# A change to a kernel

A Trainium2 kernel in raw Bass. Each change is traced through the code before it is run; then its result is given, and at the end why.

## The inputs

From the reference program:

~~~python
D_MODEL = 1024
BATCH = 1
SEQ = 512
DEPTH = 2
DEC_BATCH = 1
DEC_SEQ = 64
PAST_LEN = 512
F32 = jnp.float32
CHUNK = 64
N_EVEN = (DEPTH + 1) // 2
N_ODD = DEPTH // 2
EPS = 1e-6
A_HEADS = 4
A_DK = D_MODEL // A_HEADS
A_DV = D_MODEL // A_HEADS
A_QK = A_HEADS * A_DK
A_W = A_HEADS * A_DV
B_HEADS = 4
B_DK = D_MODEL // B_HEADS
B_DV = D_MODEL // B_HEADS
B_QK = B_HEADS * B_DK
B_W = B_HEADS * B_DV
ROPE_BASE = 10000.0
C_HEADS = 4
C_DK = D_MODEL // 2 // C_HEADS
C_DV = D_MODEL // C_HEADS
C_QK = C_HEADS * C_DK
C_W = C_HEADS * C_DV
C_RANK = 16
C_TAU = 16.0
D_DK = 128
D_DV = 128
D_HEADS = D_MODEL // D_DK
D_QK = D_HEADS * D_DK
D_W = D_HEADS * D_DV
CONV_W = 4
CONV_CH = 2 * D_QK + D_W
EVEN_IN = 2 * A_QK + 2 * A_W + 2 * B_QK + B_W + A_W + B_W + 2 * A_HEADS
ODD_IN = 2 * C_QK + C_W + C_RANK + 2 * D_QK + D_W + 2 * D_HEADS + C_W + D_W
kernel_name = 'hybrid_stream_mlstm_ret_gla_gdn'
~~~

The reference program's inputs, by name, type and shape:

~~~text
x_prompt: float32 [1, 512, 1024]
x_sample: float32 [1, 64, 1024]
c_prompt: float32 [1, 1024]
c_sample: float32 [1, 1024]
state_mlstm_C: float32 [1, 1, 4, 256, 256]
state_mlstm_n: float32 [1, 1, 4, 256]
state_mlstm_m: float32 [1, 1, 4]
state_ret: float32 [1, 1, 4, 256, 256]
state_gla: float32 [1, 1, 4, 128, 256]
state_gdn: float32 [1, 1, 8, 128, 128]
cache_gdn_conv: float32 [1, 1, 3, 3072]
w_ada: float32 [2, 1024, 3072]
b_ada: float32 [2, 3072]
g_pre: float32 [2, 1024]
g_post: float32 [2, 1024]
w_in_even: float32 [1, 1024, 9224]
b_if_even: float32 [1, 8]
g_head_even: float32 [1, 2048]
w_out_even: float32 [1, 2048, 1024]
w_in_odd: float32 [1, 1024, 7200]
w_a2: float32 [1, 16, 512]
b_a2: float32 [1, 512]
conv_w: float32 [1, 4, 3072]
a_log: float32 [1, 8]
dt_bias: float32 [1, 8]
g_head_odd: float32 [1, 2048]
w_out_odd: float32 [1, 2048, 1024]
~~~

## The kernel

This version passes the check below. Parts that the changes do not touch are left out, as marked.

~~~python
from contextlib import ExitStack
import numpy as np
import concourse.bass as bass
from concourse import mybir
F32 = mybir.dt.float32
F32R = mybir.dt.float32r
U32 = mybir.dt.uint32
ACT = mybir.ActivationFunctionType
ALU = mybir.AluOpType
AX = mybir.AxisListType
P = 128
D = 1024
# ... lines 13 to 17 left out
T = PT + 1
PAD = 2
EPS = 1e-6
NEG = -1e30
EVEN_H, GLA_H, GDN_H = 4, 4, 8
# ... lines 23 to 62 left out
        self.sem, self.per, self.first = sem, per, first
    def done(self, turn, k):
        return self.sem, turn * self.per + (self.first + k + 1)
# ... lines 66 to 138 left out
class Front:
    def __init__(self, nc, ph, M, IN, ada_at):
# ... lines 141 to 155 left out
        self.ss, self.ms, self.rs = sb("x_ss", [P, T]), sb("x_ms", [P, T]), sb("x_rs", [P, T])
# ... lines 157 to 191 left out
    def act(self, act, high_qk):
# ... lines 193 to 209 left out
        for t in range(T):
# ... lines 211 to 214 left out
            act.activation(self.junk[0:R, :], self.x[0:R, t, :], ACT.Square, accum_out=self.ss[0:R, t:t + 1]).then_inc(self.sq.sem, 1)
# ... lines 216 to 241 left out
    def pool(self, pool):
# ... lines 243 to 245 left out
        for t in range(T):
            R = rows(t)
            pool.wait_ge(*self.sq.done(0, t))
            pool.tensor_scalar(self.ms[0:R, t:t + 1], self.ss[0:R, t:t + 1], 1.0 / D, EPS, ALU.mult, ALU.add).then_inc(self.mean.sem, 1)
            pool.wait_ge(*self.mean.done(0, t))
            pool.tensor_tensor(self.rs[0:R, t:t + 1], self.ms[0:R, t:t + 1], M.c("half", R), ALU.pow).then_inc(self.rstd.sem, 1)
# ... lines 252 to 366 left out
class MemoryGates:
    def __init__(self, ph, M, IN, OUT, front):
# ... lines 369 to 375 left out
        self.loaded, self.taken, self.cleared = s("gate_rows_loaded", 16 * 3), s("gate_rows_taken", 4), s("gate_cleared", 2)
        self.S = {n: s("gate_ls_" + n) for n in ("abs", "exp", "plus", "log")}
# ... lines 378 to 409 left out
    def dve_abs(self, dve):
        dve.memset(self.mprev[:, 0:1], 0.0).then_inc(self.cleared.sem, 1)
        dve.memset(self.col[:], 0.0).then_inc(self.cleared.sem, 1)
# ... lines 413 to 433 left out
    def dve_rows(self, dve):
# ... lines 435 to 437 left out
        dve.wait_ge(*self.cleared.done(0, 0))
# ... lines 439 to 465 left out
    def dve_columns(self, dve):
        M, H, bank, col, bro, arg = self.M, EVEN_H, self.M["ps"][5], self.col, self.bro, self.arg
        dve.wait_ge(*self.cols_psum.done(0, 0))
        dve.wait_ge(*self.cleared.done(0, 1))
# ... lines 470 to 579 left out
class DeltaGates:
    def __init__(self, nc, ph, M, IN):
        sb, sig, H = ph.sb, ph.counter, GDN_H
# ... lines 583 to 589 left out
        (self.taken, self.abs_ready, self.exp_ready, self.exp_a, self.plus_ready, self.log_ready, self.rows_ready, self.cols_psum,
         self.args_ready, self.exps, self.beta, self.cleared) = (OneShot(nc, ph, "gate_" + n) for n in (
# ... lines 592 to 603 left out
    def dve_abs(self, dve):
        gi = self.gi[:]
        dve.wait_ge(self.taken.sem, 1)
        dve.memset(self.col[:], 0.0).then_inc(self.cleared.sem, 1)
# ... lines 608 to 649 left out
    def dve_columns(self, dve):
        M, H, bank, col, bro, arg = self.M, self.H, self.M["ps"][5], self.col, self.bro, self.arg
        dve.wait_ge(self.cols_psum.sem, 1)
        dve.wait_ge(self.cleared.sem, 1)
# ... lines 654 to 673 left out
        self.sem = nc.alloc_semaphore(f"{ph.name}_{name}")
        ph.counters.append(self)
def heads(nc, M, IN, OUT, kind):
# ... lines 677 to 695 left out
    with Phase(nc, M, {"A": "mlstm", "B": "retention", "C": "gla"}[kind], first=1) as ph:
        sb, sig = ph.sb, ph.counter
# ... lines 698 to 732 left out
        if kind == "A":
            E, arg = sb("E", [P, P]), sb("E_arg", [P, P])
            logit_ready, decay_ready = sig("logit_ready", T), sig("decay_ready", T)
# ... lines 736 to 739 left out
        if kind == "C":
# ... lines 741 to 746 left out
            wal = sig("w_a2_loaded", 16)
            Lg = {n: sig("ls_" + n) for n in ("abs", "exp", "plus", "log")}
            ls_psum, ls_copied = sig("ls_psum", 2), sig("ls_copied", 2)
            shifted, exps, eend_ready = sig("b_shifted"), sig("b_exps", 2), sig("block_exps")
            sc_ready, nS_ready = sig("state_scaled_ready", PT), led("state_new_ready", T)
        first = FirstLoads(ph, M, IN, {"A": "retention", "B": "output0", "C": "gdn"}[kind])
        NC = (NG + DV) // P
        after = {"A": (0, 2, 4, 5, 6, 7), "B": (0, 2, 4, 6), "C": (-1, -1, 0, 2)}[kind]
        wql = [sig(f"w_qk_loaded{i}", 16 * CT // 2) for i in range(2)]
        wvl = [sig(f"w_v_loaded{i}", 16 * len(range(i, NC, VS))) for i in range(VS)]
        qk_high, qk_low, v_high, v_low = sig("w_qk_split_high", CT), sig("w_qk_split_low", CT), sig("w_v_split_high", NC), led("w_v_split_low", NC)
        sl = sig("state_loaded", 32 if kind == "A" else 16)
        p_st, s_st = led("prompt_state_stored", 32 if kind == "A" else 16), led("sample_state_stored", 32 if kind == "A" else 16)
        qk_psum, qk_copied, qk_ready = sig("qk_psum", NP, lead=NP), led("qk_copied", NP), sig("qk_ready")
        filled, cleared = sig("filled"), sig("cleared", 2)
        gates_psum, tanh_done, scores_psum, scores_ready, nums_psum, squared, mean_ready, rstd_ready = (sig(n, T) for n in (
# ... lines 763 to 767 left out
        v_half, gates_half, gates_summed = sig("sample_v_half"), sig("sample_gates_half"), sig("sample_gates_summed")
        if kind == "A":
            den, hg_ready = sig("den_step", 4 * T), led("h_gated_ready", T)
        NL = {"A": 0, "B": 11, "C": 4}[kind]
        lk = sig("vector_step", NL)
# ... lines 773 to 806 left out
        with nc.Block() as block:
# ... lines 808 to 877 left out
            def _(pool):
# ... lines 879 to 881 left out
                with pool.Fori(0, H) as h:
                    for t in range(T):
# ... lines 884 to 886 left out
                        pool.tensor_scalar(sm[0:R, 4:5], sm[0:R, 3:4], ms_scale, EPS, ALU.mult, ALU.add).then_inc(mean_ready.sem, 1)
                        pool.wait_ge(*mean_ready.done(h, t))
                        pool.tensor_tensor(sm[0:R, 5:6], sm[0:R, 4:5], M.c("half", R), ALU.pow).then_inc(rstd_ready.sem, 1)
# ... lines 890 to 1156 left out
            def _(dve):
                dve.memset(v_sample[:], 0.0).then_inc(cleared.sem, 1)
                if kind != "A":
                    dve.memset(qk[:, :, TOK:], 0.0).then_inc(cleared.sem, 1)
                if kind == "A":
                    dve.memset(v[:, DV:NV], 1.0).then_inc(filled.sem, 1)
                    dve.wait_ge(*cleared.done(0, 0))
# ... lines 1164 to 1375 left out
                            if later and tt == PT - 1:
                                later.dve_take(dve, h)
                            for d in range(2):
                                last = dve.tensor_scalar(M["gT"][:, bass.ds(h * 2 + (g_row + d), 1), cols(tt)].rearrange("p a t -> p (a t)"),
                                                         PS[7][:, d * P:d * P + rows(tt)], M["vec"][:, bass.ds(h * 2 + (g_col + d), 1)],
                                                         None, ALU.mult)
                            last.then_inc(gT_copied.sem, 1)
                            if later and tt == PT - 1 and ahead is None:
                                later.dve_finish(dve, h)
                        if t in (1, 2):
                            low_qk(dve, ahead, t - 1)
                            if ahead is None and kind in "AC":
                                qk_slot_free(dve, H, t - 1)
                                first.dve_split(dve, qkl, qkh, t - 1)
                        if later and t == 0:
                            later_step(h)
                        if kind == "C" and gates and t < PT - 1:
                            (chain.dve_abs, chain.dve_plus, chain.dve_decay)[t](dve)
                        if kind == "C" and t < 2 and isinstance(h, int) and h == 1:
                            (chain.dve_rows, chain.dve_ends)[t](dve)
                    if kind != "C" or ahead is not None:
                        link.close()
                if kind == "A":
                    front.dve(dve, lambda ct: low_qk(dve, 0, ct))
                    dve.memset(qk[:, :, TOK:], 0.0).then_inc(cleared.sem, 1)
                elif kind == "B":
                    dve.sem_inc(qk_low.sem, 2)
                else:
                    for ct in range(2):
                        low_qk(dve, 0, ct)
                if lead:
                    turn(0, 1, True)
                if kind == "C":
                    turn(1, 2)
                    chain.dve_beta(dve)
                with dve.Fori(2 if kind == "C" else lead, H - 1) as h:
                    turn(h, h + 1)
                turn(H - 1, None)
def gdn_heads(nc, M, IN, OUT):
    H = GDN_H
    NL = len(LEVELS)
    W = 3 + SEQ + 3 + DEC
    C = W - 3
    S0 = SEQ + 3
    PS = M["ps"]
    w_in = IN["w_in_odd"][0].rearrange("(k p) n -> p k n", p=P)
    sec = [2 * D + RANK + i * D for i in range(3)] + [6 * D + RANK + 2 * H]
    TB = (4, 6, 2, 3, 5)
    LEVEL_FILL = ((38, 39, 40, 42, 43, 45), (45, 46, 47, 48, 49, 50), (50, 50, 51, 51, 52))
    END_FILL = ((52, 54, 55), (55, 57, 58), (58, 59, 60), (60, 61, 62), (62, 63, 64))
    def conv_cols(t):
        return slice(t * P, (t + 1) * P) if t < PT else slice(S0, S0 + DEC + PAD)
    with Phase(nc, M, "gdn", first=1) as ph:
        sb, sig = ph.sb, ph.counter
        place = M["x"][:].rearrange("p t d -> p (t d)")
        wraw = place[:, 0:4 * D].rearrange("p (a k c) -> p a k c", a=4, k=KT)
        wh, wl = M["w_high"], M["w_low"]
        pj, cvs, thc = sb("pre_conv", [P, 3, W]), sb("conv", [P, 3, C + PAD]), sb("tanh_conv", [P, 3, C])
        cv = cvs[:, :, 0:C]
        tk = sb("qkv_tokens", [P, T, 3, P])
        sqs = thc[:].rearrange("p a b -> p (a b)")[:, 0:T * 2 * P].rearrange("p (t a d) -> p t a d", t=T, a=2)
        kn, qn, kbe, kg, bv = (sb(n, [P, T, P]) for n in ("k_norm", "q_norm", "k_beta_decay", "k_end", "v_beta"))
        ss, ms, rn, mh = (sb(n, [P, T, 2]) for n in ("ss2", "ms2", "rn2", "minus_half"))
        sc = sb("scales", [P, 4, T])
        kT, qT = sb("kT", [P, TOK + PAD]), sb("qT", [P, TOK + PAD])
        E = sb("E", [P, 2, TOK])
        AT, atT = sb("AT", [P, TOK]), sb("attnT", [P, TOK + PAD])
        XX, Q = sb("X_and_XT", [P, 2, TOK + PAD]), sb("Q", [P, TOK + PAD])
        X, XT = XX[:, 0, :], XX[:, 1, :]
        wN = Q
        ML = sb("A_level", [P, 2, TOK + PAD])
        u, o_a, o_even, o_odd, g, sqj = (place[:, 4 * D + i * P:4 * D + (i + 1) * P] for i in range(6))
        o = (o_even, o_odd)
        zr, tz = (x[:].rearrange("p t d -> p (t d)")[:, 0:TOK] for x in (kn, qn))
        zs = sb("z_silu", [P, TOK])
        sm = sb("small", [P, 2, 4])
        St = [M["gates"][:, 0, i * P:(i + 1) * P] for i in range(2)]
        newc = M["gates"][:, 1, 0:144].rearrange("p (i c) -> p i c", i=2)
        cr = pj[0:72, 0, 0:2 * P].rearrange("p (i c) -> p i c", i=2)
        names = {"w_loaded0": 16, "w_loaded1": 16, "w_loaded2": 16, "w_loaded3": 16, "state_loaded": 16, "prompt_stored": 16,
# ... lines 1456 to 1462 stand in the diff
                 "YY_psum": 2 * NL, "XT_ready": 2 * NL, "X_psum": 2 * (NL - 1), "X_copied": 2 * (NL - 1), "sample_XT": 1, "w_psum": 1, "w_copied": 1, "kv_scaled": 1, "kg_scaled": 1, "bv_scaled": 1,
                 "u_psum": T, "u_copied": T, "o_psum": T, "o_copied": T, "o_ready": PT, "squared": T, "mean_ready": T, "rstd_ready": T,
                 "state_psum": T, "state_ready": T, "g_ready": T, "gT_psum": T, "gT_copied": T}
        names.update({"w_split_high": 4, "w_split_low": 4})
        led = {n: 1 for n in (
            "proj_copied", "cache_saved", "z_ready", "ss_ready", "tok_psum", "kq_psum", "attn_ready", "kv_scaled", "kg_scaled", "prompt_stored",
            "sample_stored", "state_ready", "u_copied", "o_psum", "o_copied", "o_ready", "g_ready", "gT_psum")}
# ... lines 1470 to 1476 stand in the diff
        def stationary(x, t):
            n = array_rows(t)
            return x[0:n, t * P:t * P + n]
        def moving(x, t):
            return x[0:array_rows(t), t * P:t * P + rows(t)]
        def bank(n, t, width=DEC):
            return PS[n[0]][:, t * P:(t + 1) * P] if t < PT else PS[5][0:DEC + PAD, n[1]:n[1] + width]
        def blocks(x):
            return x.rearrange("p (t c) -> p t c", t=PT)
        def each_block(c):
            return c.rearrange("p (a c) -> p a c", a=1).broadcast_to([P, PT, P])
        N, Z, Y = Q, X, XT
        def group(i, sample=True):
            return ((0, 1), (2, 3) + ((PT,) if sample else ()))[i]
        def even_bank(t, n=DEC, width=DEC):
            return PS[2 + 4 * (t // 2)][:, t % 2 * P:(t % 2 + 1) * P] if t < PT else PS[6][0:n, 2 * P:2 * P + width]
        def odd_bank(t, n=DEC):
            return PS[3 + t // 2][:, t % 2 * P:(t % 2 + 1) * P] if t < PT else PS[5][0:n, 0:DEC]
        def half(i):
            return slice(2 * i * P, 2 * (i + 1) * P)
        def project(pe, h, a, b):
            for i in range(a, b) if h is not None else ():
                n, k = divmod(i, KT)
                ct, half = divmod(n, 2)
                if k == 0:
                    if half == 0:
                        pe.wait_ge(*s["w_split_low"].done(h, ct))
                    pe.wait_ge(*(s["proj_copied"].done(h, n - 2) if n >= 2 else s["proj_copied"].before(h, 0)))
                to = slice(half * HALF, (half + 1) * HALF)
                last = split_matmul(pe, PS[half][:, 0:HALF], (wh[:, ct % 2, k, :], wl[:, ct % 2, k, :]),
                                    (M["hT_high"][:, k, to], M["hT_low"][:, k, to]), k == 0, k == KT - 1)
                if k == KT - 1:
                    last.then_inc(s["proj_psum"].sem, 1)
        def slot_free(eng, h, ct):
            if ct >= 2:
                eng.wait_ge(*s["proj_psum"].done(h, 2 * (ct - 2) + 1))
            else:
                eng.wait_ge(*s["proj_psum"].done(h - 1, 2 * (ct + 2) + 1))
        def high(act, h, ct):
            if h is None:
                return
            act.wait_ge(*s[f"w_loaded{ct}"].done(h, 15))
            slot_free(act, h, ct)
            act.activation(wh[:, ct % 2], wraw[:, ct], ACT.Copy).then_inc(s["w_split_high"].sem, 1)
        def low(dve, h, ct):
            if h is None:
                return
            dve.wait_ge(*s["w_split_high"].done(h, ct))
            slot_free(dve, h, ct)
            dve.tensor_tensor(wl[:, ct % 2], wraw[:, ct], wh[:, ct % 2].bitcast(F32), ALU.subtract).then_inc(s["w_split_low"].sem, 1)
        def take_projection(act, h, n):
            if h is None:
                return
            ct, half = divmod(n, 2)
            if n == 0:
                act.wait_ge(*s["cache_saved"].before(h, 0))
            if n == 6:
                act.wait_ge(*s["z_ready"].before(h, 0))
                act.wait_ge(*s["kq_psum"].before(h, 0))
            act.wait_ge(*s["proj_psum"].done(h, n))
            if ct == 3:
                act.activation(zr[:, half * HALF:(half + 1) * HALF], PS[half][:, 0:HALF], ACT.Copy).then_inc(s["proj_copied"].sem, 1)
            elif half == 0:
                act.activation(pj[:, ct, 3:3 + HALF], PS[0][:, 0:HALF], ACT.Copy).then_inc(s["proj_copied"].sem, 1)
            else:
                act.activation(pj[:, ct, 3 + HALF:3 + SEQ], PS[1][:, 0:SEQ - HALF], ACT.Copy)
                act.activation(pj[:, ct, 6 + SEQ:W], PS[1][:, SEQ - HALF:HALF], ACT.Copy).then_inc(s["proj_copied"].sem, 1)
        def tanh_conv(act, h, ct):
            if h is None:
                return
            act.wait_ge(*s["conv_ready"].done(h, ct))
            if ct == 0:
                act.wait_ge(*s["ss_ready"].before(h, 0))
            act.activation(thc[:, ct, :], cv[:, ct, :], ACT.Tanh, scale=0.5).then_inc(s["tanh_conv"].sem, 1)
        def tanh_z(act, h):
            if h is None:
                return
            act.wait_ge(*s["proj_copied"].done(h, 7))
            act.activation(tz, zr, ACT.Tanh, scale=0.5).then_inc(s["tanh_z"].sem, 1)
        def convolve(dve, h, ct, j0=0, j1=4):
            if h is None:
                return
            if ct == 0 and j0 == 0:
                dve.wait_ge(*s["cache_saved"].before(h, 0))
                dve.wait_ge(*s["tok_psum"].before(h, 0))
# ... lines 1562 to 1595 left out
        def pe_turn(pe, h, ahead, previous):
# ... lines 1597 to 1599 left out
            def turn_tokens(t):
                for i in range(3):
                    last = pe.transpose(PS[TB[t]][0:array_rows(t), i * P:(i + 1) * P], cvs[:, i, conv_cols(t)], M.c("ident", P, P))
                last.then_inc(s["tok_psum"].sem, 1)
# ... lines 1604 to 1623 left out
            pe.wait_ge(*s["tok_copied"].done(h, T - 1))
# ... lines 1625 to 1686 left out
            pe.wait_ge(*s["kv_scaled"].done(h, 0))
            for t in range(T):
# ... lines 1689 to 1694 left out
                last = pe.matmul(out, kbe[0:array_rows(t), t, :], moving(XT, t), start=True, stop=True)
# ... lines 1696 to 1725 left out
        def act_turn(act, h, ahead, second):
            for t in range(T):
# ... lines 1728 to 1730 left out
                act.wait_ge(*s["tok_psum"].done(h, t))
                act.activation(tk[0:R, t, :, :], PS[TB[t]][0:R, 0:3 * P].rearrange("p (a d) -> p a d", a=3), ACT.Copy
                               ).then_inc(s["tok_copied"].sem, 1)
            act.wait_ge(*s["tok_copied"].done(h, T - 1))
            act.wait_ge(*s["silu_ready"].done(h, 2))
            act.activation(sqs, tk[:, :, 0:2, :], ACT.Square).then_inc(s["tok_squared"].sem, 1)
# ... lines 1737 to 1750 left out
            take_projection(act, ahead, 2)
            take_projection(act, ahead, 3)
            act.wait_ge(*s["X1_psum"].done(h, 0))
            act.activation(X[:, 0:SEQ], PS[4][:, :], ACT.Copy)
            act.activation(X[0:DEC, SEQ:TOK], PS[5][0:DEC, 0:DEC], ACT.Copy).then_inc(s["X1_copied"].sem, 1)
            for n in range(NL):
                for i in range(2):
                    act.wait_ge(*s["N_psum"].done(h, 2 * n + i))
                    last = act.activation(N[:, half(i)], PS[2 + 4 * i][:, 0:2 * P], ACT.Copy)
                    if i:
                        last = act.activation(N[0:DEC, SEQ:TOK], even_bank(PT), ACT.Copy)
                    last.then_inc(s["N_copied"].sem, 1)
                for i in range(2):
                    act.wait_ge(*s["Z_psum"].done(h, 2 * n + i))
                    last = act.activation(Z[:, half(i)], PS[3 + i][:, 0:2 * P], ACT.Copy)
                    if i and n < NL - 1:
                        last = act.activation(Z[0:DEC, SEQ:TOK], odd_bank(PT), ACT.Copy)
                    last.then_inc(s["Z_copied"].sem, 1)
                if n == 0:
                    high(act, ahead, 3)
                    take_projection(act, ahead, 4)
                    act.wait_ge(*s["scale_b"].done(h, 0))
                    for t in range(T):
                        R = rows(t)
                        last = act.activation(kg[0:R, t, :], tk[0:R, t, 1, :], ACT.Copy, scale=sc[0:R, 3, t:t + 1])
                    last.then_inc(s["kg_scaled"].sem, 1)
                elif n == 1:
                    tanh_conv(act, ahead, 0)
                    take_projection(act, ahead, 5)
                    for t in range(T):
                        R = rows(t)
                        last = act.activation(bv[0:R, t, :], tk[0:R, t, 2, :], ACT.Copy, scale=M["gcols"][0:R, 2, t, bass.ds(h, 1)])
                    last.then_inc(s["bv_scaled"].sem, 1)
                else:
                    tanh_conv(act, ahead, 1)
                    high(act, second, 0)
                for i in range(2) if n < NL - 1 else ():
                    act.wait_ge(*s["X_psum"].done(h, 2 * n + i))
                    last = act.activation(X[:, half(i)], PS[2 + 4 * i][:, 0:2 * P], ACT.Copy)
                    if i:
                        last = act.activation(X[0:DEC, SEQ:TOK], even_bank(PT), ACT.Copy)
                    last.then_inc(s["X_copied"].sem, 1)
            act.wait_ge(*s["w_psum"].done(h, 0))
            act.activation(wN[:, 0:SEQ], PS[2][:, :], ACT.Copy, scale=-1.0)
            act.activation(wN[:, SEQ:TOK], PS[5][:, 0:DEC], ACT.Copy, scale=-1.0).then_inc(s["w_copied"].sem, 1)
            for t in range(T):
                R = rows(t)
                act.wait_ge(*s["u_psum"].done(h, t))
                act.wait_ge(*s["o_psum"].before(h, t))
                act.activation(u[0:R, :], PS[6][0:R, 0:P], ACT.Copy).then_inc(s["u_copied"].sem, 1)
                act.wait_ge(*s["o_psum"].done(h, t))
                if t == 0:
                    act.wait_ge(*s["g_ready"].before(h, 0))
                elif t >= 2:
                    act.wait_ge(*s["o_ready"].done(h, t - 2))
                act.activation((o_a if t else o[0])[0:R, :], PS[7][0:R, P:2 * P], ACT.Copy).then_inc(s["o_copied"].sem, 1)
                act.wait_ge(*(s["o_ready"].done(h, t - 1) if t else s["o_copied"].done(h, t)))
                act.activation(sqj[0:R, :], o[t % 2][0:R, :], ACT.Square, accum_out=sm[0:R, t % 2, 0:1]).then_inc(s["squared"].sem, 1)
                if t == 0:
                    tanh_conv(act, ahead, 2)
                if t == 1:
                    take_projection(act, ahead, 6)
                if t == 4:
                    take_projection(act, ahead, 7)
                if t >= PT - 1:
                    i = t - PT + 1
                    act.wait_ge(*s["state_ready"].done(h, t))
                    act.dma_start(OUT[("pgdn", "sgdn")[i]][0, 0][bass.ds(h, 1)].rearrange("a p v -> p (a v)"), St[i][:]
                                  ).then_inc(s[("prompt_stored", "sample_stored")[i]].sem, 16)
        def dve_turn(dve, h, ahead, second):
            def norm(t):
                R = rows(t)
                dve.wait_ge(*s["rstd_ready"].done(h, t))
                dve.wait_ge(*s["gT_psum"].before(h, t))
                dve.tensor_scalar(g[0:R, :], o[t % 2][0:R, :], sm[0:R, t % 2, 2:3], None, ALU.mult).then_inc(s["g_ready"].sem, 1)
            def take_g(t):
                dve.wait_ge(*s["gT_psum"].done(h, t))
                dve.scalar_tensor_tensor(M["gT"][:, bass.ds(h + 8, 1), cols(t)].rearrange("p a t -> p (a t)"), gT_bank(t),
                                         M["vec"][:, bass.ds(h + 56, 1)], zs[:, cols(t)], ALU.mult, ALU.mult
                                         ).then_inc(s["gT_copied"].sem, 1)
# ... lines 1831 to 1844 stand in the diff
            def spread(x):
# ... lines 1846 to 1851 stand in the diff
                for t in range(T):
                    R = rows(t)
                    at = E[0:R, i, t * P:t * P + R]
# ... lines 1855 to 1860 stand in the diff
                    dve.wait_ge(*cacheT_psum.done(0, i))
                    dve.tensor_copy(cr[:, i, :], PS[i][0:72, 0:P]).then_inc(cacheT_copied.sem, 1)
            dve.wait_ge(*s["kk_psum"].done(h, 0))
            dve.wait_ge(*s["E_ready"].done(h, 1))
            dve.tensor_tensor(AT[:, 0:SEQ], PS[2][:, :], E[:, 1, 0:SEQ], ALU.mult)
            dve.tensor_tensor(AT[0:DEC, SEQ:TOK], PS[5][0:DEC, 0:DEC], E[0:DEC, 1, SEQ:TOK], ALU.mult).then_inc(s["A_ready"].sem, 1)
            dve.wait_ge(*s["A_ready"].done(h, 0))
            dve.tensor_tensor(blocks(Q[:, 0:SEQ]), blocks(AT[:, 0:SEQ]), each_block(M.c("levels")[:, 0:P]), ALU.mult)
            dve.tensor_tensor(tiles(Q, PT), tiles(AT, PT), M.c("levels", DEC)[:, 0:DEC], ALU.mult).then_inc(s["A1_ready"].sem, 1)
            dve.wait_ge(*s["A1_ready"].done(h, 0))
            dve.tensor_tensor(blocks(XT[:, 0:SEQ]), each_block(M.c("ident")), blocks(Q[:, 0:SEQ]), ALU.subtract)
# ... lines 1872 to 1881 stand in the diff
                    low(dve, ahead, 3)
                elif n == 2:
                    silu_conv(dve, ahead, 0)
                    dve.wait_ge(*s["Z_psum"].done(h, 2 * n + 1))
                    dve.tensor_tensor(XT[0:DEC, SEQ:TOK], XT[0:DEC, SEQ:TOK], odd_bank(PT), ALU.subtract).then_inc(s["sample_XT"].sem, 1)
                for i in range(2):
                    dve.wait_ge(*s["ZZ_psum"].done(h, 2 * n + i))
                    if n:
                        dve.wait_ge(*s["XT_ready"].done(h, 2 * (n - 1) + i))
                    last = dve.tensor_tensor(Y[:, half(i)], XT[:, half(i)], PS[2 + 4 * i][:, 0:2 * P], ALU.add)
                    if i and n < NL - 1:
                        last = dve.tensor_tensor(Y[0:DEC, SEQ:TOK], XT[0:DEC, SEQ:TOK], even_bank(PT), ALU.add)
                    last.then_inc(s["Y_ready"].sem, 1)
                for i in range(2):
                    dve.wait_ge(*s["YY_psum"].done(h, 2 * n + i))
                    dve.wait_ge(*s["Y_ready"].done(h, 2 * n + i))
                    last = dve.tensor_tensor(XT[:, half(i)], Y[:, half(i)], PS[3 + i][:, 0:2 * P], ALU.subtract)
                    if i and n < NL - 1:
                        last = dve.tensor_tensor(XT[0:DEC, SEQ:TOK], Y[0:DEC, SEQ:TOK], odd_bank(PT), ALU.subtract)
                    last.then_inc(s["XT_ready"].sem, 1)
            silu_conv(dve, ahead, 1)
            for t in range(T):
                R, S = rows(t), St[t // PT]
                if t == 0:
                    dve.wait_ge(*s["prompt_stored"].before(h, 0))
                if t == PT:
                    dve.wait_ge(*s["state_loaded"].done(h, 15))
                dve.wait_ge(*s["state_psum"].done(h, t))
                if t == 0:
                    dve.tensor_copy(S[:], PS[4][:, 0:P]).then_inc(s["state_ready"].sem, 1)
                else:
                    dve.wait_ge(*s["state_ready"].before(h, t))
                    dve.scalar_tensor_tensor(S[:], S[:], M["gcols"][:, 4, t, bass.ds(h, 1)], PS[4][:, 0:P], ALU.mult, ALU.add
                                             ).then_inc(s["state_ready"].sem, 1)
                dve.wait_ge(*s["o_copied"].done(h, t))
                if t:
                    if t >= 2:
                        dve.wait_ge(*s["g_ready"].done(h, t - 2))
                    dve.scalar_tensor_tensor(o[t % 2][0:R, :], PS[7][0:R, 0:P], M["gcols"][0:R, 0, t, bass.ds(h, 1)], o_a[0:R, :],
                                             ALU.mult, ALU.add).then_inc(s["o_ready"].sem, 1)
                    norm(t - 1)
                if t >= 2:
                    take_g(t - 2)
                if t == 0:
                    save_cache(dve, ahead)
                elif t == 1:
                    low(dve, second, 0)
                elif t == 2:
                    silu_conv(dve, ahead, 2)
            norm(T - 1)
# ... lines 1932 to 1942 stand in the diff
                    pool.wait_ge(*s["N_psum"].done(h, 2 * n - 3))
                lev = M.c("levels")[:, (n + 1) * P:(n + 2) * P]
                for t in range(T):
                    R = rows(t)
                    last = pool.tensor_tensor(tiles(ML[:, n % 2, :], t), tiles(AT, t), lev[0:R, 0:R], ALU.mult)
                last.then_inc(s["level_ready"].sem, 1)
            for t in range(T):
                R = rows(t)
                pool.wait_ge(*s["squared"].done(h, t))
                pool.sem_inc(M.passed, 1)
                pool.tensor_scalar(sm[0:R, t % 2, 1:2], sm[0:R, t % 2, 0:1], 1.0 / P, EPS, ALU.mult, ALU.add).then_inc(s["mean_ready"].sem, 1)
                pool.wait_ge(*s["mean_ready"].done(h, t))
                pool.tensor_tensor(sm[0:R, t % 2, 2:3], sm[0:R, t % 2, 1:2], M.c("half", R), ALU.pow).then_inc(s["rstd_ready"].sem, 1)
        with nc.Block() as block:
            @block.sync
            def _(sp):
                def load(h, ct):
                    sp.dma_start(wraw[:, ct], w_in[:, :, bass.ds(h * P + sec[ct], P)]).then_inc(s[f"w_loaded{ct}"].sem, 16)
                def load_G(h):
                    sp.wait_ge(*s["attn_ready"].before(h, 0))
                    sp.dma_start(E[:].rearrange("p i t -> p (i t)"), M["G_rows"][bass.ds(h, 1), :].broadcast_to([P, 2 * TOK])
                                 ).then_inc(s["G_loaded"].sem, 16)
                for ct in range(4):
                    sp.sem_inc(s[f"w_loaded{ct}"].sem, 16)
                with sp.Fori(1, H) as h:
                    for ct in range(4):
                        sp.wait_ge(*s["w_split_low"].done(h - 1, ct))
                        load(h, ct)
                    load_G(h - 1)
                sp.wait_ge(*s["w_split_low"].done(H - 1, 3))
                load_G(H - 1)
                first.start(sp)
                for i, name in enumerate(("pconv", "sconv")):
                    sp.wait_ge(*cacheT_copied.done(0, i))
                    sp.dma_start(OUT[name][0, 0].rearrange("r (c p) -> (r c) p", p=P), cr[:, i, :]).then_inc(cache_stored.sem, 16)
                sp.wait_ge(*s["prompt_stored"].before(H, 0))
                sp.wait_ge(*s["sample_stored"].before(H, 0))
                first.finish(sp)
                sp.wait_ge(*cache_stored.done(0, 31))
# ... lines 1982 to 1988 stand in the diff
            def _(pe):
                pe.wait_ge(M.first_psum, 4)
                pe.wait_ge(*s["proj_copied"].before(0, 0))
                pe.sem_inc(s["proj_psum"].sem, 2)
                project(pe, 0, 2 * KT, 8 * KT)
                pe_turn(pe, 0, 1, None)
                with pe.Fori(1, H - 1) as h:
                    pe_turn(pe, h, h + 1, h - 1)
                pe_turn(pe, H - 1, None, H - 2)
                turn_g(pe, H - 1, T - 2)
                turn_g(pe, H - 1, T - 1)
            @block.scalar
            def _(act):
                act.sem_inc(s["w_split_high"].sem, 2)
                for n in range(8):
                    take_projection(act, 0, n)
                    if n in (1, 3):
                        high(act, 0, n // 2 + 2)
                    if n == 5:
                        high(act, 1, 0)
                    if n in (3, 5, 7):
                        tanh_conv(act, 0, (n - 3) // 2)
                with act.Fori(0, H - 2) as h:
                    act_turn(act, h, h + 1, h + 2)
                act_turn(act, H - 2, H - 1, None)
                act_turn(act, H - 1, None, None)
            @block.vector
            def _(dve):
                dve.sem_inc(s["w_split_low"].sem, 2)
                dve.memset(pj[:, :, 0:3], 0.0).then_inc(cleared.sem, 1)
                for x in (cvs[:, :, C:C + PAD], kT[:, TOK:], qT[:, TOK:], XX[:, :, SEQ:], Q[:, SEQ:], ML[:, :, SEQ:], atT[:, SEQ:],
                          kg[:, PT, :], bv[:, PT, :]):
                    dve.memset(x, 0.0)
                for ct in range(3):
                    if ct < 2:
                        low(dve, 0, ct + 2)
                    convolve(dve, 0, ct)
                    if ct:
                        silu_conv(dve, 0, ct - 1)
                    else:
                        dve.memset(tk[:], 0.0)
                save_cache(dve, 0)
                silu_conv(dve, 0, 2)
                low(dve, 1, 0)
                with dve.Fori(0, H - 2) as h:
                    dve_turn(dve, h, h + 1, h + 2)
                dve_turn(dve, H - 2, H - 1, None)
                dve_turn(dve, H - 1, None, None)
def cacheT_of(M, h, ct):
    return M["cacheT"][:].rearrange("p (r c) -> p r c", r=3)[:, :, bass.ds(h + 8 * ct, 1)].rearrange("p r a -> p (r a)")
def new_cache_of(newc, i, h, ct):
    return newc[:, i, :].rearrange("p (r c) -> p r c", r=3)[:, :, bass.ds(h + 8 * ct, 1)].rearrange("p r a -> p (r a)")
def output(nc, M, IN, OUT, l):
    K, NQ = 16, D // QUARTER
    ORDER = (PT,) + tuple(range(PT))
    GROUPS = [(0, 2 * c, 2) for c in range(8)] + [(q, 4 * c, 4) for q in range(1, NQ) for c in range(4)]
    NORM = l == 0
    H = GDN_H
    RANKS, ALPHA, BETA = 0, 32, 64
    PS = M["ps"]
    def group(q, k):
        return k // 2 if q == 0 else 8 + 4 * (q - 1) + k // 4
    def g_group(pos, k):
        return 0 if pos == 0 else 1 + 2 * (pos - 1) + k // 8
    def step(q, pos):
        return T * q + pos
    with Phase(nc, M, f"output{l}") as ph:
        sb, sig = ph.sb, ph.counter
        gT, gh, gl, hT = M.gT[l], M.g_high[l], M.g_low[l], M.hT[1]
        pair = sb("sample_pair", [P, K, P], F32R)
        spare_at = nc.sbuf_base
        wt = sb("w_split", [P, 2, 2, K, QUARTER], F32R)
        raw = sb("w_raw", [P, 2, 4, QUARTER])
        first_w = M["x"][:].rearrange("p t d -> p (t d)")[:, 0:K * QUARTER].rearrange("p (k c) -> p k c", k=K)
        y = M["x"]
        spare = nc.alloc_sbuf_tensor_at(f"output{l}_spare", [P, 8 * D], F32, offset=spare_at)
        xs = spare[:, 0:3 * D].rearrange("p (a d) -> p a d", a=3)
        xn = spare[:, 3 * D:5 * D].rearrange("p (a d) -> p a d", a=2)
        ht = spare[:, 5 * D:7 * D].rearrange("p (a k t) -> p a k t", a=2, k=KT)
        gate = sb("gate", [P, 2, 2, QUARTER])
        sq, half = sb("squares", [P, QUARTER]), sb("sample_half", [DEC, QUARTER])
        ss = sb("ss", [P, T, NQ])
        tot, ms, rs, s2, m2, r2 = (sb(n, [P, T]) for n in ("ss_total", "ms", "rs", "x_ss", "x_ms", "x_rs"))
        w_loaded = [sig(f"w_loaded{i}", 16 * 6) for i in range(2)]
        gate_loaded = [sig(f"gate_loaded{i}", 64) for i in range(2)]
        w_hi, w_lo, g_hi, g_lo = sig("w_high", len(GROUPS)), sig("w_low", len(GROUPS)), sig("g_high", 9), sig("g_low", 9)
        y_psum, squared, gated = sig("y_psum", NQ * T), sig("y_squared", NQ * T), sig("y_gated", NQ * T)
        y_half, y_sum = sig("sample_half", NQ), sig("sample_sum", NQ)
        tot_ready, mean_ready, rstd_ready, x_ready = (sig(n, T) for n in ("ss_total_ready", "mean", "rstd", "x_ready"))
        x_loaded = [sig(f"x_loaded{i}", 32) for i in range(3)]
        x_stored = [sig(f"x_stored{i}", 32) for i in range(3)]
        if NORM:
            first = FirstLoads(ph, M, IN, "gla")
            xsq, mean2, rstd2, xn_ready, xT_psum, ev_act, ev_dve, h_hi, h_lo = (sig(n, T) for n in (
                "x_squared", "x_mean", "x_rstd", "xn", "xT_psum", "h_act", "h_dve", "h_high", "h_low"))
            pair_hi, pair_lo = sig("hT_pair_high"), sig("hT_pair_low")
# ... lines 2085 to 2088 left out
            wg_cleared, wg_loaded = sig("w_gates_cleared"), sig("w_gates_loaded", 16 * 4)
            wg_hi, wg_lo, signs, cache_loaded = sig("w_gates_high"), sig("w_gates_low"), sig("minus_dt"), sig("cache_loaded", 16)
            cache_psum, cache_copied = sig("cache_psum"), sig("cache_copied")
            gates_psum, gates_copied = sig("gates_psum", 2), sig("gates_copied", 6)
# ... lines 2093 to 2096 left out
        with nc.Block() as block:
# ... lines 2098 to 2156 left out
            def _(pool):
                ph.clear_left()
                def root(pos, total, mean, rstd, ready, mean_sig, rstd_sig):
# ... lines 2160 to 2162 left out
                    pool.tensor_scalar(mean[0:R, t:t + 1], total[0:R, t:t + 1], 1.0 / D, EPS, ALU.mult, ALU.add).then_inc(mean_sig.sem, 1)
                    pool.wait_ge(*mean_sig.done(0, pos))
                    pool.tensor_tensor(rstd[0:R, t:t + 1], mean[0:R, t:t + 1], M.c("half", R), ALU.pow).then_inc(rstd_sig.sem, 1)
                for pos in range(T):
                    root(pos, tot, ms, rs, tot_ready, mean_ready, rstd_ready)
# ... lines 2168 to 2228 left out
            def _(act):
# ... lines 2230 to 2243 left out
                def squares(q, pos):
# ... lines 2245 to 2256 left out
                    act.activation(sq[0:R, :], src, ACT.Square, accum_out=ss[0:R, t, q:q + 1]).then_inc(squared.sem, 1)
# ... lines 2258 to 2316 left out
            def _(dve):
# ... lines 2318 to 2344 left out
                def total(pos):
# ... lines 2346 to 2348 left out
                    dve.tensor_reduce(tot[0:R, t:t + 1], ss[0:R, t, :], AX.X, ALU.add).then_inc(tot_ready.sem, 1)
# ... lines 2350 to 2502 left out
~~~

## The check

Each version is built for the chip and then run in the instruction-level simulator with its race detector on. The run must end, and the outputs must be finite and agree with the reference within bounds. A version can fail by a data race, a semaphore race, a deadlock, NaN or inf, wrong values, a read of memory that it has not written, or a refusal by the build. The simulator fills memory that was never written with NaN and refuses most reads of bytes that still belong to an earlier tile.

## Change 1, to the kernel above

~~~diff
--- before.py
+++ after.py
@@ -1456,7 +1456,7 @@
                  "sample_stored": 16, "G_loaded": 16, "arg_ready": 1, "E_ready": 2, "proj_psum": 8, "proj_copied": 8,
                  "cache_put": 1, "conv_step": 9, "conv_ready": 3, "tanh_conv": 3, "silu_ready": 3, "cache_saved": 1, "tanh_z": 1,
                  "z_ready": 1,
-                 "tok_psum": T, "tok_copied": T, "tok_squared": 1, "ss_ready": 1, "ms_ready": 1, "rn_ready": 1, "scale_a": 1, "scale_b": 1,
+                 "tok_psum": T, "tok_copied": T, "tok_squared": 1, "ss_ready": 1, "ms_ready": 1, "rn_ready": 2, "scale_a": 2, "scale_b": 1,
                  "kq_norm": 1, "kq_psum": 1, "kq_copied": 1, "kk_psum": 1, "A_ready": 1, "attn_ready": 1, "level_ready": NL,
                  "A1_ready": 1, "XT1_ready": 1, "X1_psum": 1, "X1_copied": 1,
                  "N_psum": 2 * NL, "N_copied": 2 * NL, "Z_psum": 2 * NL, "Z_copied": 2 * NL, "ZZ_psum": 2 * NL, "Y_ready": 2 * NL,
@@ -1470,7 +1470,7 @@
         led.update(proj_psum=8, gT_copied=T)
         s = {n: sig(n, k, lead=led.get(n, 0)) for n, k in names.items()}
         first = FirstLoads(ph, M, IN, "output1")
-        cleared = sig("cleared")
+        cleared, half_set = sig("cleared"), sig("half_set")
         cacheT_psum, cacheT_copied, cache_stored = sig("cache_psum", 2), sig("cache_copied", 2), sig("cache_stored", 32)
         def tiles(x, t):
             return x[0:rows(t), t * P:t * P + rows(t)]
@@ -1831,14 +1831,15 @@
             low(dve, ahead, 1)
             dve.wait_ge(*s["tok_squared"].done(h, 0))
             dve.tensor_reduce(ss[:], sqs, AX.X, ALU.add).then_inc(s["ss_ready"].sem, 1)
+            dve.wait_ge(*s["ss_ready"].done(h, 0))
+            dve.tensor_scalar(ms[:], ss[:], 0.25, EPS, ALU.mult, ALU.add).then_inc(s["ms_ready"].sem, 1)
             dve.wait_ge(*s["tanh_z"].done(h, 0))
             dve.wait_ge(*s["gT_copied"].before(h, 0))
             dve.scalar_tensor_tensor(zs[:], tz, 1.0, zr, ALU.add, ALU.mult).then_inc(s["z_ready"].sem, 1)
             dve.wait_ge(*s["rn_ready"].done(h, 0))
             dve.wait_ge(*s["kv_scaled"].before(h, 0))
             dve.wait_ge(*s["kg_scaled"].before(h, 0))
-            dve.tensor_scalar(sc[:, 0, :], rn[:, :, 1], 0.5, None, ALU.mult)
-            dve.tensor_scalar(sc[:, 1, :], rn[:, :, 0], 0.5 * P ** -0.5, None, ALU.mult).then_inc(s["scale_a"].sem, 1)
+            dve.tensor_scalar(sc[:, 0, :], rn[:, :, 1], 0.5, None, ALU.mult).then_inc(s["scale_a"].sem, 1)
             dve.wait_ge(*s["scale_a"].done(h, 0))
             def gcol(i):
                 return M["gcols"][:, i, :, bass.ds(h, 1)].rearrange("p t a -> p (t a)")
@@ -1846,6 +1847,9 @@
                 return x.rearrange("p (t a) -> p t a", a=1).broadcast_to([P, T, P])
             dve.wait_ge(*s["z_ready"].done(h, 0))
             dve.tensor_tensor(kn[:], tk[:, :, 1, :], spread(sc[:, 0, :]), ALU.mult)
+            dve.wait_ge(*s["rn_ready"].done(h, 1))
+            dve.tensor_scalar(sc[:, 1, :], rn[:, :, 0], 0.5 * P ** -0.5, None, ALU.mult).then_inc(s["scale_a"].sem, 1)
+            dve.wait_ge(*s["scale_a"].done(h, 1))
             dve.tensor_tensor(qn[:], tk[:, :, 0, :], spread(sc[:, 1, :]), ALU.mult).then_inc(s["kq_norm"].sem, 1)
             dve.wait_ge(*s["G_loaded"].done(h, 15))
             for i, name in ((1, "neg_strict"), (0, "neg_causal")):
@@ -1855,6 +1859,10 @@
                     last = dve.scalar_tensor_tensor(at, at, M["Gcol"][0:R, t, bass.ds(h, 1)],
                                                     M.c(name, R)[:, 0:R], ALU.subtract, ALU.add)
             last.then_inc(s["arg_ready"].sem, 1)
+            dve.tensor_tensor(sc[:, 2, :], sc[:, 0, :], gcol(1), ALU.mult)
+            dve.tensor_tensor(sc[:, 3, :], sc[:, 0, :], gcol(3), ALU.mult).then_inc(s["scale_b"].sem, 1)
+            dve.wait_ge(*s["scale_b"].done(h, 0))
+            dve.tensor_tensor(kbe[:], tk[:, :, 1, :], spread(sc[:, 2, :]), ALU.mult).then_inc(s["kv_scaled"].sem, 1)
             low(dve, ahead, 2)
             if ahead is None:
                 for i in range(2):
@@ -1872,10 +1880,6 @@
             dve.tensor_tensor(tiles(XT, PT), M.c("ident", DEC, DEC), tiles(Q, PT), ALU.subtract)
             dve.tensor_tensor(atT[0:DEC, SEQ:TOK], PS[5][0:DEC, DEC:2 * DEC], E[0:DEC, 0, SEQ:TOK], ALU.mult).then_inc(s["XT1_ready"].sem, 1)
             dve.tensor_tensor(atT[:, 0:SEQ], PS[3][:, :], E[:, 0, 0:SEQ], ALU.mult).then_inc(s["attn_ready"].sem, 1)
-            dve.tensor_tensor(sc[:, 2, :], sc[:, 0, :], gcol(1), ALU.mult)
-            dve.tensor_tensor(sc[:, 3, :], sc[:, 0, :], gcol(3), ALU.mult).then_inc(s["scale_b"].sem, 1)
-            dve.wait_ge(*s["scale_b"].done(h, 0))
-            dve.tensor_tensor(kbe[:], tk[:, :, 1, :], spread(sc[:, 2, :]), ALU.mult).then_inc(s["kv_scaled"].sem, 1)
             for n in range(NL):
                 convolve(dve, ahead, n)
                 if n == 1:
@@ -1932,11 +1936,10 @@
             take_g(T - 2)
             take_g(T - 1)
         def pool_turn(pool, h):
-            pool.wait_ge(*s["ss_ready"].done(h, 0))
+            pool.wait_ge(*s["ms_ready"].done(h, 0))
             pool.sem_inc(M.passed, 1)
-            pool.tensor_scalar(ms[:], ss[:], 0.25, EPS, ALU.mult, ALU.add).then_inc(s["ms_ready"].sem, 1)
-            pool.wait_ge(*s["ms_ready"].done(h, 0))
-            pool.tensor_tensor(rn[:], ms[:], mh[:], ALU.pow).then_inc(s["rn_ready"].sem, 1)
+            for i in (1, 0):
+                pool.tensor_tensor(rn[:, :, i], ms[:, :, i], mh[:, :, i], ALU.pow).then_inc(s["rn_ready"].sem, 1)
             pool.wait_ge(*s["A_ready"].done(h, 0))
             for n in range(NL):
                 if n >= 2:
@@ -1982,7 +1985,8 @@
             @block.gpsimd
             def _(pool):
                 ph.clear_left()
-                pool.memset(mh[:], -0.5)
+                pool.memset(mh[:], -0.5).then_inc(half_set.sem, 1)
+                pool.wait_ge(*half_set.done(0, 0))
                 with pool.Fori(0, H) as h:
                     pool_turn(pool, h)
             @block.tensor
~~~

### Trace

**Step 1. The hunks, in order.**
- `names`: `rn_ready` and `scale_a` go from 1 to 2 per head.
- A new counter `half_set` is made beside `cleared`.
- `dve_turn`, start: a wait on `ss_ready`, then `ms` is written on VectorE with `ms_ready`. The write of `sc[:, 1, :]` leaves its place, and the write of `sc[:, 0, :]` now carries `scale_a`.
- After `kn`: wait `rn_ready` (h,1), write `sc[:, 1, :]`, increment and wait `scale_a` (h,1), then `qn`.
- After `arg_ready`: `sc[:, 2, :]`, `sc[:, 3, :]`, `scale_b` and `kbe` with `kv_scaled` arrive. The same four lines leave the place after `attn_ready`.
- `pool_turn`: waits on `ms_ready`. `ms` is no longer written here, and `rn` is written as two columns, i = 1 and then 0.
- gpsimd start: the memset of `mh` now increments `half_set`, which is waited.

**Step 2. Counts.** By the printed form `turn * self.per + (self.first + k + 1)`, leads aside, `rn_ready` gives 1 and 2 for head 0, 7 and 8 for head 3, and 15 and 16 for head 7. Pool increments twice per head, for i = 1 and i = 0. `scale_a` has the same numbers and two VectorE increments per head. Neither name is in `led`, before or after. `ms_ready` stays at one increment per head, now from VectorE alone, so each semaphore has one incrementing engine. Does another waiter use `scale_a` or `rn_ready`? None is printed; lines 1562 to 1595 and 1737 to 1750 are not shown.

**Step 3. Is the index order right?** Pool writes `rn[:, :, 1]` first. `sc[:, 0, :]` reads `rn[:, :, 1]` after `rn_ready` (h,0). `sc[:, 1, :]` reads `rn[:, :, 0]` after `rn_ready` (h,1). Could the second Pool instruction complete first? The Trainium skill's GPSIMD page says an instruction completes when all eight cores are done, and the TensorE page calls the engine's queue strict FIFO, per core. So the second cannot complete before the first. Each core also touches only its own 16 partitions. The two column writes are disjoint, and neither reads the other's output.

**Step 4. `ms` on VectorE.** `ss` is written by `tensor_reduce` with `ss_ready`, and `dve.wait_ge(*s["ss_ready"].done(h, 0))` stands before the read. That wait matters, because the VectorE page warns that a same-engine read after write is not made safe by the drain. Both operands are fp32 tiles in SBUF with two immediates, which is a legal VectorE form. Pool then reads `ms` after `ms_ready`.

Overwriting at head h+1: Pool's reads of `ms` for head h ended with `rn_ready` (h,1), which VectorE waited before `qn`. `ss` at h+1 is rewritten after that same wait, which lies behind `ms_ready` and so behind the read of `ss`. Activation's `tanh_conv` still waits on `ss_ready`, raised by the reduction that reads `sqs`; its meaning is unchanged.

**Step 5. `rn` overwritten by Pool at h+1.** Pool waits `ms_ready` of h+1. Before that increment VectorE had passed `scale_a` (h,0) and (h,1), the completions of both readers of `rn`. Closed for both columns.

**Step 6. `kn`, `qn` and their aliases.** `zr` and `tz` lie in `kn` and `qn`. `zs` reads both, and `dve.wait_ge(*s["z_ready"].done(h, 0))` still precedes `kn`, hence also `qn`. `kn` reads `sc[:, 0, :]` behind `scale_a` (h,0), and `qn` reads `sc[:, 1, :]` behind `scale_a` (h,1). `kq_norm` is on `qn`, the later of the two in an in-order queue, so it still covers `kn`.

**Step 7. The moved block's inputs.** `sc[:, 2, :]` and `sc[:, 3, :]` read `sc[:, 0, :]`, covered by the earlier wait on `scale_a` (h,0), and `gcol(1)`, `gcol(3)`, which this phase only reads in the printed lines. `gcol` and `spread` are defined above the new place. `kbe` reads `sc[:, 2, :]` after the wait on `scale_b`, whose increment sits on the later of the two writes. It reads `tk[:, :, 1, :]`, which `kn` already read this turn; `tok_squared` covers it, since Activation waits `tok_copied` (h, T-1) before squaring.

**Step 8. The moved block's overwrites.** Is Activation of head h-1 still reading `sc[:, 3, :]`? `kg_scaled.before(h, 0)` was waited earlier in the turn. The old reader of `sc[:, 2, :]` is `kbe` of h-1, covered by `kv_scaled.before(h, 0)`.

Is TensorE still reading `kbe` of h-1 in `pe.matmul(out, kbe[...]...)`? Its product reaches `wN` through `w_psum` and `w_copied`. VectorE's turn h-1 ended after `state_psum` and `o_copied` for t = 4. `o_copied` for t = 0 already follows `u_copied` on Activation, behind `w_psum` in its program. Matmuls complete in program order by the TensorE page, so the wait covers all five reads. For head 0 nothing has read `kbe`. The new place is still inside turn h, so this order holds for heads 1, 4 and 7 alike.

**Step 9. What did the later `kv_scaled` and `scale_b` imply?** Formerly both followed `attn_ready` and `XT1_ready` on VectorE. TensorE waits `kv_scaled` and then reads `kbe` and the final `XT`. Its matmul chain needs `Y_ready` and `XT_ready` of the levels, VectorE instructions after `attn_ready`; Activation's Z, X and N evacuations depend on that chain too. The exact TensorE waits in 1625 to 1686 are not shown. Yet `kv_scaled` never stood behind the level loop, even before the change, so it could not have protected the final `XT`. It could have carried `atT`, but the state and output products come after `w_copied`, hence after the last `YY_psum`, which consumes `Y_ready`, later than `attn_ready`.

Activation's `scale_b` guards only `kg`, written at n = 0 after `N_psum` and `Z_psum` of this head; TensorE reached those after head h-1's reads of `kg`. Nothing there used `attn_ready`.

**Step 10. Can it deadlock?** VectorE at head 0: reduce, wait its own `ss_ready`, raise `ms_ready`, wait `tanh_z` and so on, wait `rn_ready` 1, then 2. Pool needs only `ms_ready` for both. At head h, Pool must first finish the `squared` loop of h-1, fed by Activation from `o_ready`, raised by VectorE in turn h-1. Its last `norm(T - 1)` already needs that Pool step. The moved block adds no cross-engine wait. `M.passed` keeps one increment at this place per head.

**Step 11. Startup and legality.** `mh` is now written, signalled and waited before the loop; one increment meets `done(0, 0)`. The Pool operands become `[P, T]` fp32 SBUF views with an element step of 2, a shape Pool can address, with no PSUM. One more semaphore is allocated; the total in use cannot be formed, and growth is small. SBUF does not grow.

**Step 12. Weighing.** Arithmetic is the same: mean factor 0.25, power -0.5, scales 0.5 and 0.5·P^-0.5. The riskiest new access is the earlier overwrite of `kbe` against TensorE's reads for the previous head, closed by `dve.wait_ge(*s["o_copied"].done(h, t))` at the end of the preceding turn. The split `rn` is closed by `rn_ready` (h,1). Unseen waiters on the recounted semaphores remain a small risk. The forecast is a pass.

Verdict before the run: it passes the check (chance of passing: 91 in 100).

### Result

The version passed the check. It also gave the right result on a Trainium2 chip.

## Why change 1 passed

A near version failed with a data race:

~~~text
RaceCondition: Single-core race (core 0)
READ(gdn_minus_half) without proper synchronization with prior op WRITE(gdn_minus_half) which is Pool instruction #159, but this READ is only synchronized with Pool instructions through #158.
Prior Instruction I-10997 :  PL Memset out=[dt.float32@gdn_minus_half_set:[[10, 128], [1, 10]]] mode=Const constant=3204448256 
Current Instruction I-11007 :  PL TensorTensor out=[dt.float32@gdn_rn2_set+1:[[10, 128], [2, 5]]] in=[dt.float32@gdn_ms2_set+1:[[10, 128], [2, 5]], dt.float32@gdn_minus_half_set+1:[[10, 128], [2, 5]]] op=AluOpType.pow  update:S[gdn_rn_ready]++1
~~~

From that version to this one:

~~~diff
--- before.py
+++ after.py
@@ -1471,5 +1471,5 @@
         s = {n: sig(n, k, lead=led.get(n, 0)) for n, k in names.items()}
         first = FirstLoads(ph, M, IN, "output1")
-        cleared = sig("cleared")
+        cleared, half_set = sig("cleared"), sig("half_set")
         cacheT_psum, cacheT_copied, cache_stored = sig("cache_psum", 2), sig("cache_copied", 2), sig("cache_stored", 32)
         def tiles(x, t):
@@ -1986,5 +1986,6 @@
             def _(pool):
                 ph.clear_left()
-                pool.memset(mh[:], -0.5)
+                pool.memset(mh[:], -0.5).then_inc(half_set.sem, 1)
+                pool.wait_ge(*half_set.done(0, 0))
                 with pool.Fori(0, H) as h:
                     pool_turn(pool, h)
~~~

The easiest break is `mh`. Pool writes it once with `pool.memset` and reads it in every `ALU.pow` that writes `rn`; the pow in the `squared` loop reads `M.c("half", R)` instead. In the starting kernel that read was covered indirectly: Pool itself ran `pool.tensor_scalar(ms[:], ...)` after the memset, and waited for its `ms_ready` before the pow. Change 1 moves that instruction to VectorE, so at head 0 a wait on `ms_ready` no longer says anything about the earlier Pool memset.

The message shows this. The pow that writes `gdn_rn2_set+1` (column i = 1, the first of the two) reads `gdn_minus_half`, written by Pool #159, but it is synchronized only "through #158". The memset is the one instruction not covered.

The deciding lines are `pool.memset(mh[:], -0.5).then_inc(half_set.sem, 1)` and `pool.wait_ge(*half_set.done(0, 0))`, before the loop. The message supplies the rule: a Pool read of a Pool write needs proper synchronization that reaches that write, here a wait. The code shows which wait does. The split itself holds because VectorE waits `rn_ready` (h,0) before `sc[:, 0, :]` and (h,1) before `sc[:, 1, :]`. This version also gave the right result on the chip; the near version there is not run.

The trace in hindsight. The forecast was right. Step 11 closed the real risk, "signalled and waited before the loop", but did not say that moving `ms` removed the old cover; step 12 ranked `kbe` as riskiest instead.

Step 10 is false in "fed by Activation from `o_ready`": for t = 0 the square waits `s["o_copied"].done(h, t)`, and only t = 1 to 4 wait `o_ready`. The absence of a cycle stands.

Steps 8 and 9 rest on left-out TensorE lines, for `w_psum` standing behind all five `kbe` reads and for the reads of `kg` and `atT`; step 2 leaves unseen waiters open. The simulator pass settles these doubts for the simulator, and the chip gave the right result.

To carry over. When an instruction moves off an engine, check what else its semaphore had ordered there: a wait on the moved increment no longer covers earlier writes by the old engine that the new engine had not waited for, such as, at head 0 here, a constant set once before the loop.
